# Final RMS norm tail: sums of squares gathered in one PSUM bank, square roots taken straight from PSUM, sample row split off, output column split moved

A Trainium2 kernel in raw Bass, reviewed for correctness before it was run.

## The reference

~~~python
import jax, jax.numpy as jnp
from jax import lax
import numpy as np
D_MODEL = 1024
BATCH = 1
SEQ = 256
DEPTH = 2
DEC_BATCH = 8
DEC_SEQ = 1
PAST_LEN = 256
PAGE_SIZE = 128
N_HEADS = 8
HEAD_DIM = D_MODEL // N_HEADS
QKV_W = N_HEADS * HEAD_DIM
IDX_HEADS = 4
IDX_DIM = 64
TOPK_MAX = 256
IDX_Q_BLOCK = 64
ROPE_THETA = 10000.0
IDX_SCALE = (IDX_DIM * IDX_HEADS) ** -0.5
ATTN_IN_W = 3 * QKV_W + IDX_HEADS * IDX_DIM + IDX_DIM + IDX_HEADS
ATTN_SPLITS = (QKV_W, 2 * QKV_W, 3 * QKV_W, 3 * QKV_W + IDX_HEADS * IDX_DIM,
               3 * QKV_W + IDX_HEADS * IDX_DIM + IDX_DIM)
LRU_WIDTH = D_MODEL
LRU_BLOCKS = 8
LRU_BLOCK_W = LRU_WIDTH // LRU_BLOCKS
RG_C = 8.0
REC_CONV_W = 4
D_FF = 2816
FFN_CONV_W = 3
RMS_EPS = 1e-6
N_ATTN_LAYERS = (DEPTH + 1) // 2
N_REC_LAYERS = DEPTH // 2
kernel_name = "dsa_rglru_convffn_hybrid_step"
def rmsnorm(x, g):
    xf = x.astype(jnp.float32)
    y = xf * lax.rsqrt(jnp.mean(xf * xf, axis=-1, keepdims=True) + RMS_EPS) * g.astype(jnp.float32)
    return y.astype(x.dtype)
def rope(x, pos):
    d = x.shape[-1]
    half = d // 2
    inv = ROPE_THETA ** (-jnp.arange(half, dtype=jnp.float32) * 2.0 / d)
    ang = pos.astype(jnp.float32)[:, None] * inv[None, :]
    cos = jnp.cos(ang)[None, :, None, :]
    sin = jnp.sin(ang)[None, :, None, :]
    xf = x.astype(jnp.float32)
    x1, x2 = xf[..., :half], xf[..., half:]
    return jnp.concatenate([x1 * cos - x2 * sin, x2 * cos + x1 * sin], axis=-1).astype(x.dtype)
def causal_dwconv(x, buf, w, b):
    width = w.shape[0]
    t = x.shape[1]
    xp = jnp.concatenate([buf.astype(x.dtype), x], axis=1)
    y = b + sum(xp[:, k:k + t] * w[k] for k in range(width))
    return y, xp[:, -(width - 1):]
def attn_project(a, pos, w_in):
    bsz, t, _ = a.shape
    q, k, v, qi, ki, wi = jnp.split(a @ w_in, ATTN_SPLITS, axis=-1)
    q = rope(q.reshape(bsz, t, N_HEADS, HEAD_DIM), pos)
    k = rope(k.reshape(bsz, t, N_HEADS, HEAD_DIM), pos)
    v = v.reshape(bsz, t, N_HEADS, HEAD_DIM)
    qi = rope(qi.reshape(bsz, t, IDX_HEADS, IDX_DIM), pos)
    ki = rope(ki[:, :, None, :], pos)[:, :, 0]
    return q, k, v, qi, ki, wi
def indexer_topk(qi, wi, ki, q_pos, n_keys, topk):
    s = jnp.einsum('bqhd,bsd->bqhs', qi, ki, preferred_element_type=jnp.float32)
    score = jnp.einsum('bqhs,bqh->bqs', jax.nn.relu(s), wi.astype(jnp.float32)) * IDX_SCALE
    causal = jnp.arange(n_keys)[None, :] <= q_pos[:, None]
    score = jnp.where(causal[None], score, -jnp.inf)
    _, idx = lax.top_k(score, topk)
    valid = idx <= q_pos[None, :, None]
    return idx, valid
def sparse_attend(q, k_sel, v_sel, valid):
    logits = jnp.einsum('bqhd,bqkhd->bqhk', q, k_sel, preferred_element_type=jnp.float32) * (HEAD_DIM ** -0.5)
    logits = jnp.where(valid[:, :, None, :], logits, -jnp.inf)
    p = jax.nn.softmax(logits, axis=-1)
    return jnp.einsum('bqhk,bqkhd->bqhd', p.astype(v_sel.dtype), v_sel)
def dsa_prompt(q, k, v, qi, ki, wi):
    bsz, s = q.shape[:2]
    topk = min(TOPK_MAX, s // 4)
    nb = s // IDX_Q_BLOCK
    gather = jax.vmap(lambda src, ib: src[ib])
    def blk(args):
        qb, qib, wib, start = args
        q_pos = start + jnp.arange(IDX_Q_BLOCK)
        idx, valid = indexer_topk(qib, wib, ki, q_pos, s, topk)
        return sparse_attend(qb, gather(k, idx), gather(v, idx), valid)
    to_blocks = lambda t: jnp.moveaxis(t.reshape(bsz, nb, IDX_Q_BLOCK, *t.shape[2:]), 1, 0)
    out = lax.map(blk, (to_blocks(q), to_blocks(qi), to_blocks(wi), jnp.arange(nb) * IDX_Q_BLOCK))
    return jnp.moveaxis(out, 0, 1).reshape(bsz, s, N_HEADS, HEAD_DIM)
def dsa_sample(q, k_new, v_new, qi, ki_new, wi, pool_k, pool_v, pool_ki, layer, page_table):
    db, t = q.shape[:2]
    past = page_table.shape[1] * PAGE_SIZE
    n_keys = past + t
    topk = min(TOPK_MAX, n_keys // 4)
    ki_past = pool_ki[layer, page_table].reshape(db, past, IDX_DIM)
    ki_all = jnp.concatenate([ki_past.astype(ki_new.dtype), ki_new], axis=1)
    q_pos = past + jnp.arange(t)
    idx, valid = indexer_topk(qi, wi, ki_all, q_pos, n_keys, topk)
    in_past = idx < past
    pidx = jnp.minimum(idx, past - 1)
    phys = jnp.take_along_axis(page_table, (pidx // PAGE_SIZE).reshape(db, -1), axis=1).reshape(idx.shape)
    off = pidx % PAGE_SIZE
    nidx = jnp.clip(idx - past, 0, t - 1)
    gather = jax.vmap(lambda src, ib: src[ib])
    def pick(pool, new):
        old = pool[layer, phys, off].astype(new.dtype)
        return jnp.where(in_past[..., None, None], old, gather(new, nidx))
    return sparse_attend(q, pick(pool_k, k_new), pick(pool_v, v_new), valid)
def block_diag(x, w):
    xb = x.reshape(*x.shape[:-1], LRU_BLOCKS, LRU_BLOCK_W)
    return jnp.einsum('btnc,ncd->btnd', xb, w).reshape(x.shape)
def rglru_mixer(a, conv_buf, h0, w_in, w_conv, b_conv, w_ga, b_ga, w_gx, b_gx, lam, w_out):
    gate, xb = jnp.split(a @ w_in, 2, axis=-1)
    xc, new_buf = causal_dwconv(xb, conv_buf, w_conv, b_conv)
    r = jax.nn.sigmoid((block_diag(xc, w_ga) + b_ga).astype(jnp.float32))
    ig = jax.nn.sigmoid((block_diag(xc, w_gx) + b_gx).astype(jnp.float32))
    log_a = -RG_C * r * jax.nn.softplus(-lam.astype(jnp.float32))
    a_t = jnp.exp(log_a)
    b_t = jnp.sqrt(-jnp.expm1(2.0 * log_a)) * ig * xc.astype(jnp.float32)
    def step(h, ab):
        h = ab[0] * h + ab[1]
        return h, h
    h_last, hs = lax.scan(step, h0.astype(jnp.float32), (jnp.swapaxes(a_t, 0, 1), jnp.swapaxes(b_t, 0, 1)))
    hs = jnp.swapaxes(hs, 0, 1).astype(a.dtype)
    y = (jax.nn.gelu(gate) * hs) @ w_out
    return y, new_buf, h_last.astype(a.dtype)
def conv_ffn(a, buf, w_up, w_conv, b_conv, w_down):
    gate, val = jnp.split(a @ w_up, 2, axis=-1)
    gate_c, new_buf = causal_dwconv(gate, buf, w_conv, b_conv)
    return (jax.nn.gelu(gate_c) * val) @ w_down, new_buf
def setup_inputs(seed: int = 0) -> dict:
    key = jax.random.key(seed)
    ks = jax.random.split(key, 32)
    n_pages = PAST_LEN // PAGE_SIZE
    n_used = DEC_BATCH * n_pages
    n_phys = n_used + max(1, n_used // 4)
    f32 = jnp.float32
    nrm = lambda k, shape, scale: jax.random.normal(k, shape, f32) * scale
    lru_base = jax.random.uniform(ks[21], (N_REC_LAYERS, LRU_WIDTH), f32, 0.9, 0.999)
    return {
        "x_prompt": nrm(ks[0], (BATCH, SEQ, D_MODEL), 1.0),
        "x_sample": nrm(ks[1], (DEC_BATCH, DEC_SEQ, D_MODEL), 1.0),
        "cache_k": nrm(ks[2], (N_ATTN_LAYERS, n_phys, PAGE_SIZE, N_HEADS, HEAD_DIM), 1.0),
        "cache_v": nrm(ks[3], (N_ATTN_LAYERS, n_phys, PAGE_SIZE, N_HEADS, HEAD_DIM), 1.0),
        "cache_kidx": nrm(ks[4], (N_ATTN_LAYERS, n_phys, PAGE_SIZE, IDX_DIM), 1.0),
        "state_lru_h": nrm(ks[5], (N_REC_LAYERS, DEC_BATCH, LRU_WIDTH), 0.5),
        "state_lru_conv": nrm(ks[6], (N_REC_LAYERS, DEC_BATCH, REC_CONV_W - 1, LRU_WIDTH), 1.0),
        "state_ffn_conv": nrm(ks[7], (DEPTH, DEC_BATCH, FFN_CONV_W - 1, D_FF), 1.0),
        "page_table": jax.random.permutation(ks[8], n_phys)[:n_used].reshape(DEC_BATCH, n_pages).astype(jnp.int32),
        "norm_mix": 1.0 + nrm(ks[9], (DEPTH, D_MODEL), 0.02),
        "norm_ffn": 1.0 + nrm(ks[10], (DEPTH, D_MODEL), 0.02),
        "norm_final": 1.0 + nrm(ks[11], (D_MODEL,), 0.02),
        "w_attn_in": nrm(ks[12], (N_ATTN_LAYERS, D_MODEL, ATTN_IN_W), D_MODEL ** -0.5),
        "w_attn_out": nrm(ks[13], (N_ATTN_LAYERS, QKV_W, D_MODEL), QKV_W ** -0.5),
        "w_rec_in": nrm(ks[14], (N_REC_LAYERS, D_MODEL, 2 * LRU_WIDTH), D_MODEL ** -0.5),
        "w_rec_conv": nrm(ks[15], (N_REC_LAYERS, REC_CONV_W, LRU_WIDTH), REC_CONV_W ** -0.5),
        "b_rec_conv": nrm(ks[16], (N_REC_LAYERS, LRU_WIDTH), 0.01),
        "w_gate_a": nrm(ks[17], (N_REC_LAYERS, LRU_BLOCKS, LRU_BLOCK_W, LRU_BLOCK_W), LRU_BLOCK_W ** -0.5),
        "b_gate_a": nrm(ks[18], (N_REC_LAYERS, LRU_WIDTH), 0.01),
        "w_gate_x": nrm(ks[19], (N_REC_LAYERS, LRU_BLOCKS, LRU_BLOCK_W, LRU_BLOCK_W), LRU_BLOCK_W ** -0.5),
        "b_gate_x": nrm(ks[20], (N_REC_LAYERS, LRU_WIDTH), 0.01),
        "lru_lambda": jnp.log(lru_base) - jnp.log1p(-lru_base),
        "w_rec_out": nrm(ks[22], (N_REC_LAYERS, LRU_WIDTH, D_MODEL), LRU_WIDTH ** -0.5),
        "w_ffn_up": nrm(ks[23], (DEPTH, D_MODEL, 2 * D_FF), D_MODEL ** -0.5),
        "w_ffn_conv": nrm(ks[24], (DEPTH, FFN_CONV_W, D_FF), FFN_CONV_W ** -0.5),
        "b_ffn_conv": nrm(ks[25], (DEPTH, D_FF), 0.01),
        "w_ffn_down": nrm(ks[26], (DEPTH, D_FF, D_MODEL), D_FF ** -0.5),
    }
def reference(x_prompt, x_sample, cache_k, cache_v, cache_kidx, state_lru_h, state_lru_conv, state_ffn_conv,
              page_table, norm_mix, norm_ffn, norm_final, w_attn_in, w_attn_out, w_rec_in, w_rec_conv,
              b_rec_conv, w_gate_a, b_gate_a, w_gate_x, b_gate_x, lru_lambda, w_rec_out, w_ffn_up,
              w_ffn_conv, b_ffn_conv, w_ffn_down):
    bsz, s, _ = x_prompt.shape
    db, t, _ = x_sample.shape
    past = page_table.shape[1] * PAGE_SIZE
    pos_p = jnp.arange(s)
    pos_s = past + jnp.arange(t)
    hp, hs = x_prompt, x_sample
    kp, vp, kip, ksm, vsm, kism = [], [], [], [], [], []
    lhp, lcp, lhs, lcs = [], [], [], []
    fcp, fcs = [], []
    for i in range(DEPTH):
        j = i // 2
        ap = rmsnorm(hp, norm_mix[i])
        asm = rmsnorm(hs, norm_mix[i])
        if i % 2 == 0:
            q, k, v, qi, ki, wi = attn_project(ap, pos_p, w_attn_in[j])
            o = dsa_prompt(q, k, v, qi, ki, wi)
            hp = hp + o.reshape(bsz, s, QKV_W) @ w_attn_out[j]
            kp.append(k); vp.append(v); kip.append(ki)
            q, k, v, qi, ki, wi = attn_project(asm, pos_s, w_attn_in[j])
            o = dsa_sample(q, k, v, qi, ki, wi, cache_k, cache_v, cache_kidx, j, page_table)
            hs = hs + o.reshape(db, t, QKV_W) @ w_attn_out[j]
            ksm.append(k); vsm.append(v); kism.append(ki)
        else:
            rec = (w_rec_in[j], w_rec_conv[j], b_rec_conv[j], w_gate_a[j], b_gate_a[j],
                   w_gate_x[j], b_gate_x[j], lru_lambda[j], w_rec_out[j])
            o, cb, hl = rglru_mixer(ap, jnp.zeros((bsz, REC_CONV_W - 1, LRU_WIDTH), ap.dtype),
                                    jnp.zeros((bsz, LRU_WIDTH), ap.dtype), *rec)
            hp = hp + o
            lhp.append(hl); lcp.append(cb)
            o, cb, hl = rglru_mixer(asm, state_lru_conv[j], state_lru_h[j], *rec)
            hs = hs + o
            lhs.append(hl); lcs.append(cb)
        ffn = (w_ffn_up[i], w_ffn_conv[i], b_ffn_conv[i], w_ffn_down[i])
        o, fb = conv_ffn(rmsnorm(hp, norm_ffn[i]), jnp.zeros((bsz, FFN_CONV_W - 1, D_FF), hp.dtype), *ffn)
        hp = hp + o
        fcp.append(fb)
        o, fb = conv_ffn(rmsnorm(hs, norm_ffn[i]), state_ffn_conv[i], *ffn)
        hs = hs + o
        fcs.append(fb)
    y_prompt = rmsnorm(hp, norm_final)
    y_sample = rmsnorm(hs, norm_final)
    new_k_prompt = jnp.stack(kp)
    new_v_prompt = jnp.stack(vp)
    new_kidx_prompt = jnp.stack(kip)
    new_k_sample = jnp.stack(ksm)
    new_v_sample = jnp.stack(vsm)
    new_kidx_sample = jnp.stack(kism)
    lru_h_prompt = jnp.stack(lhp)
    lru_conv_prompt = jnp.stack(lcp)
    lru_h_sample = jnp.stack(lhs)
    lru_conv_sample = jnp.stack(lcs)
    ffn_conv_prompt = jnp.stack(fcp)
    ffn_conv_sample = jnp.stack(fcs)
    return (y_prompt, y_sample, new_k_prompt, new_v_prompt, new_kidx_prompt, new_k_sample, new_v_sample,
            new_kidx_sample, lru_h_prompt, lru_conv_prompt, lru_h_sample, lru_conv_sample,
            ffn_conv_prompt, ffn_conv_sample)
_drawn_inputs = setup_inputs
def setup_inputs(seed=0):
    import zlib
    import numpy as np
    out = dict(_drawn_inputs(seed))
    spreads = {}
    factors = {'norm_final': 7.991, 'b_gate_a': 25.861, 'b_gate_x': 8.0, 'b_ffn_conv': 7.291}
    for name, (base, spread) in spreads.items():
        noise = np.random.default_rng([zlib.crc32(name.encode()), seed]).standard_normal(out[name].shape)
        drawn = base * np.exp(spread * noise) if base else spread * noise
        out[name] = __import__('jax').numpy.asarray(drawn.astype(out[name].dtype))
    for name, factor in factors.items():
        out[name] = (out[name] * factor).astype(out[name].dtype)
    return out
~~~

## The kernel before

This version passed the check below.

Parts that the change does not touch are left out, as marked.

~~~python
from contextlib import ExitStack
import concourse.bass as bass
from concourse import mybir
ALU = mybir.AluOpType
ACT = mybir.ActivationFunctionType
AX = mybir.AxisListType
F32 = mybir.dt.float32
F16 = mybir.dt.float16
I32 = mybir.dt.int32
U32 = mybir.dt.uint32
P = 128
D = 1024
DC = D // P
TP = 256
NS = 8
T = TP + NS
H = 8
PAST = 256
PAGE = 128
IH, ID = 4, 64
TOPK = 64
DFF = 2816
FC = DFF // P
WSCALE = 512.0
INV = 1.0 / WSCALE
SCALE = float(P) ** -0.5
IDX_SCALE = float(ID * IH) ** -0.5
EPS = 1e-6
RG_C = 8.0
OUT_OF_REACH = -1.0e30
TAKEN = -3.0e38
SLOTS = 4
ORDER = ("i0 i1 w0 q0 q1 q2 q3 q4 q5 v0 v1 q6 q7 v2 v3 v4 v5 "
         "k0 k1 k2 k3 k4 k5 k6 k7 v6 v7").split()
KIND = [(name[0], int(name[1])) for name in ORDER]
U_W = ORDER.index("w0")
U_K = [ORDER.index(f"k{h}") for h in range(H)]
U_V = [ORDER.index(f"v{h}") for h in range(H)]
U_OUT = len(ORDER)
U_UP = (U_OUT + DC, U_OUT + 6 * DC + 2 * FC)
U_DOWN = (U_UP[0] + 2 * FC, U_UP[1] + 2 * FC)
U_XB = U_DOWN[0] + 2 * DC
U_GATE = U_XB + DC
U_ROUT = U_GATE + DC
DOWN_HALF = FC // 2
EARLY = DC
OWN_HOME = [*range(U_OUT + SLOTS, U_OUT + DC), *range(U_XB, U_XB + EARLY), *range(U_XB + EARLY + SLOTS, U_ROUT + SLOTS)]
RAW_V = U_V[2:6]
SPLIT_AT = {u: u - SLOTS for u in range(SLOTS, U_OUT + SLOTS) if u not in RAW_V}
LG = 21
SAMPLE_STEP = 27
HEADS_AHEAD = SAMPLE_STEP - LG - 4
LAST_STEP = LG + 5 + 7
INSIDE = 26
VALUES_AT = 18
TURN_K = (19, 20, 21, 22, 23, 24, 25, 26)
TURN_V = (11, 12, 14, 15, 16, 17, 27, 28)
TURNS = sorted([(TURN_V[h], "v", h) for h in range(H)] + [(TURN_K[h], "k", h) for h in range(H)])
ROW_CONV_STATE = 0
ROW_H0 = 24
ROW_CONV_W = 32
ROW_CONV_B, ROW_GA_B, ROW_GX_B, ROW_LAMBDA = 36, 37, 38, 39
ROWS_REC = 40
REC_GROUP, FFN_GROUP = 120, 110
NORM_ROW = (0, 2, 1, 3)
WARM = 14
FROW_STATE, FROW_W, FROW_B, ROWS_FFN = 0, 16, 19, 20
CA_IDENT, CA_IOTA = 0, P
CA_COSH, CA_SINH, CA_COSI, CA_SINI, CA_W = (P + 1 + i * T for i in range(5))
CB_PAIR, CB_REP, CB_SAME, CB_HEAD, CB_W = 0, 512, 544, 552, 616
# ... lines 71 to 121 left out
def build(nc, a, o):
    with ExitStack() as ctx:
        def sb(name, shape, dt=F32):
            return ctx.enter_context(nc.sbuf_tensor(name, shape, dt))
        def sem(name):
            return ctx.enter_context(nc.semaphore(name))
# ... lines 128 to 260 left out
        xb = area1[:, 7392:7392 + 2 * T].rearrange("p (b t) -> p b t", b=2)
        wordsH = zH[:, DC:FC, :].rearrange("p c t -> p (c t)")
        wordsL = zL[:, DC:FC, :].rearrange("p c t -> p (c t)")
        def pair(tensor, at):
            return [tensor[:, at + i * D // 2:at + (i + 1) * D // 2].bitcast(F16) for i in range(2)]
        homes = dict(zip(OWN_HOME, [
            pair(area1, 0), pair(area1, D), pair(area1, 2 * D), pair(area1, 3 * D),
            pair(area1, 4 * T), pair(area1, DC * T), pair(area2, 0), pair(area2, DC * T),
            pair(area2, 4 * T), pair(area2, (DC + 4) * T), pair(area1, 2 * DC * T), pair(area1, 2 * DC * T + D),
            pair(scratch, 2048), pair(scratch, 2048 + D), pair(area3, DC * T), [wordsH[:, 0:D], wordsL[:, 0:D]],
            [wordsH[:, D:2 * D], wordsL[:, D:2 * D]], [wordsH[:, 2 * D:3 * D], wordsL[:, 2 * D:3 * D]], pair(ca, CA_COSH),
            [area3[:, DC * T + D:DC * T + D + D // 2].bitcast(F16), cf[:].rearrange("p r n -> p (r n)").bitcast(F16)]]))
        def halves_of(u):
            if u in homes:
                return [half.rearrange("p (c n) -> p c n", c=DC) for half in homes[u]]
            n, cols = shape(u)
            return [half[:, u % 4, 0:n, 0:cols] for half in (w_hi, w_lo)]
        acc = ctx.enter_context(nc.psum_tensor("acc", [P, SLOTS, 512], F32))
        misc = ctx.enter_context(nc.psum_tensor("misc", [P, 4, 512], F32))
        A, B, C, E = (misc[:, i, :] for i in range(4))
        AB = misc[:, 0:2, :]
        fin_bank = (E, C, acc[:, 0, :])
        ident = ca[:, CA_IDENT:CA_IDENT + P]
        loaded = [sem(f"loaded{s}") for s in range(SLOTS)]
        hi_done, lo_done = sem("hi_done"), sem("lo_done")
        unit_done = sem("unit_done")
        acc_read = sem("acc_read")
        act_kept, raw_in = sem("act_kept"), sem("raw_in")
        x_in = [sem(f"x_in{i}") for i in range(2)]
        xs_in, const_in, nrm_in, prm_in, pt_in = sem("xs_in"), sem("const_in"), sem("nrm_in"), sem("prm_in"), sem("pt_in")
        pages_in = sem("pages_in")
        rope_i_in, rope_h_in, cb_in = sem("rope_i_in"), sem("rope_h_in"), sem("cb_in")
        f_in = [sem(f"f_in{i}") for i in range(2)]
        g_in, gfin_in = sem("g_in"), sem("gfin_in")
        ss_act, ss_dve, r0tok_done = sem("ss_act"), sem("ss_dve"), sem("r0tok_done")
        xn0, xn1, s_turned, x_turned = sem("xn0"), sem("xn1"), sem("s_turned"), sem("x_turned")
        xg_done, xs_split, x_kept = sem("xg_done"), sem("xs_split"), sem("x_kept")
        rdiag_done, r0_mm, r0_kept = sem("rdiag_done"), sem("r0_mm"), sem("r0_kept")
        prm_turned, prm_kept, prm_ready = sem("prm_turned"), sem("prm_kept"), sem("prm_ready")
        fprm_turned, fprm_kept, pre_done = sem("fprm_turned"), sem("fprm_kept"), sem("pre_done")
        sq_done, ss_done = sem("sq_done"), sem("ss_done")
        rms_sum, rms_root, rinv_done, r0z_done = sem("rms_sum"), sem("rms_root"), sem("rinv_done"), sem("r0z_done")
        a_hi, a_lo = sem("a_hi"), sem("a_lo")
# ... lines 304 to 315 left out
        gidx_done, kx_turned, kx_kept = sem("gidx_done"), sem("kx_turned"), sem("kx_kept")
        kx_in = sem("kx_in")
        kg_in = [sem(f"kg_in{i}") for i in range(4)]
        vg_in = [sem(f"vg_in{i}") for i in range(4)]
        qz_zero = sem("qz_zero")
        ss_mm, ss_relu, sc_mm = sem("ss_mm"), sem("ss_relu"), sem("sc_mm")
        phys_done, phys_turned, gix_done = sem("phys_done"), sem("phys_turned"), sem("gix_done")
        st_kept, st_turned, smp_kept = sem("st_kept"), sem("st_turned"), sem("smp_kept")
        q_turned, qb_read = sem("q_turned"), sem("qb_read")
        kv_turned, kv_kept = sem("kv_turned"), sem("kv_kept")
        sl_turned, nprod_done, smx_done, sexp_done = (
            sem(n) for n in ("sl_turned", "nprod_done", "smx_done", "sexp_done"))
        sp_turned, pb_done, so_mm, so_diff, so_exp, so_done, so_hi = (
            sem(n) for n in ("sp_turned", "pb_done", "so_mm", "so_diff", "so_exp", "so_done", "so_hi"))
        lg_mm, lg_max, p_exp, p_rcp, p_norm, p_turned, p_kept, o_mm, o_hi, o_lo = (
            sem(n) for n in ("lg_mm", "lg_max", "p_exp", "p_rcp", "p_norm", "p_turned", "p_kept", "o_mm", "o_hi", "o_lo"))
        xc_part, xc_full = sem("xc_part"), sem("xc_full")
        gate_mm, gate_tanh, gate_ab, ix_done, bq_done, b_root, b_full, hs_done = (
            sem(n) for n in ("gate_mm", "gate_tanh", "gate_ab", "ix_done", "bq_done", "b_root", "b_full", "hs_done"))
        ggelu, h_added, y_full, y_hi, y_lo = (sem(n) for n in ("ggelu", "h_added", "y_full", "y_hi", "y_lo"))
        rt_copied, rt_turned, rt_kept = sem("rt_copied"), sem("rt_turned"), sem("rt_kept")
        yt_turned, yt_sq, yt_sum, yt_kept, fin_sum, fin_root, fin_r = (
            sem(n) for n in ("yt_turned", "yt_sq", "yt_sum", "yt_kept", "fin_sum", "fin_root", "fin_r"))
        yt_full = [sem(f"yt_full{i}") for i in range(3)]
        sp_exp = sem("sp_exp")
        def blocks(w):
            return w.rearrange("(c p) n -> p c n", p=P)
        w_in = blocks(a["w_attn_in"][0])
        w_out = blocks(a["w_attn_out"][0])
        w_rin = blocks(a["w_rec_in"][0])
        w_rout = blocks(a["w_rec_out"][0])
        w_up = [blocks(a["w_ffn_up"][i]) for i in range(2)]
        w_down = [blocks(a["w_ffn_down"][i]) for i in range(2)]
        Q0 = 3 * D
        stores = [0]
        def roped_home(kind, n):
            if kind == "i":
                return qiT[:, n, :], P
            if kind == "w":
                return kiT[0:ID, :], ID
            return (qT if kind == "q" else kT)[:, n, :], P
        block = ctx.enter_context(nc.Block())
        @block.sync
        def _(sp):
            def load(u, w, at, first=0):
                n, cols = shape(u)
                place = place_in_line(u)
                if place >= SLOTS:
                    sp.wait_ge(lo_done, place - SLOTS + 1)
                sp.dma_start(stage[:, place % 4, 0:n, 0:cols], w[:, first:first + n, at:at + cols]).then_inc(loaded[place % 4], 16)
            def load_in(u):
                kind, n = KIND[u]
# ... lines 368 to 445 left out
                for s in range(NS):
                    r = (s + 2) % 5 * FC
                    store(o["ffn_conv_sample"][layer, s, 1].rearrange("(c p) -> c p", p=P), trow[r:r + FC, (s + 2) // 5, :], f_stored)
            ffn(0)
            for n in range(EARLY, 2 * DC):
                load_rin(U_XB + n)
                if n == EARLY + 3:
                    ffn_state(0)
            for n in range(DC):
                load(U_ROUT + n, w_rout, n * P)
            sp.wait_ge(y_lo, DC)
            sp.dma_start(gfin, a["norm_final"].rearrange("(a d) -> a d", a=1).partition_broadcast(P)).then_inc(gfin_in, 16)
            ffn(1)
            sp.wait_ge(rt_kept, 2)
            store(o["lru_conv_prompt"][0, 0].rearrange("k (c p) -> (k c) p", p=P), trow[0:3 * DC, 2, :])
            for s in range(NS):
                store(o["lru_conv_sample"][0, s, 2].rearrange("(c p) -> c p", p=P), trow[(3 + s) * DC:(4 + s) * DC, 2, :])
            store(o["lru_h_prompt"][0, 0].rearrange("(c p) -> c p", p=P), trow[0:DC, 3, :])
            store(o["lru_h_sample"][0].rearrange("s (c p) -> (s c) p", p=P), trow[DC:9 * DC, 3, :])
            ffn_state(1)
            for half in range(2):
                cols = slice(half * D // 2, (half + 1) * D // 2)
                for t in (1, 0):
                    sp.wait_ge(yt_full[t], half + 1)
                    store(o["y_prompt"][0, t * P:(t + 1) * P, cols], ytok[:, t, cols])
            sp.wait_ge(yt_full[2], 1)
            store(o["y_sample"].rearrange("s a d -> (s a) d"), ysmp)
            copies = 3
            sp.wait_ge(stored, 16 * (stores[0] + copies))
            sp.wait_ge(kv_stored, 16 * 6)
            sp.wait_ge(f_stored, 16 * 18)
        @block.scalar
        def _(act):
            def hi(u):
                n, cols = shape(u)
                s, rounds = place_in_line(u) % 4, place_in_line(u) // 4
                act.wait_ge(loaded[s], 16 * rounds + 16)
                if units_before_home_is_free(u):
                    act.wait_ge(unit_done, units_before_home_is_free(u))
                if u == U_OUT + SLOTS:
                    act.wait_ge(qb_read, 4)
                if u == U_XB + EARLY + SLOTS + 2:
                    act.wait_ge(kv_stored, 16 * 6)
                nc.scalar.activation(halves_of(u)[0], stage[:, s, 0:n, 0:cols], ACT.Copy, scale=WSCALE).then_inc(hi_done, 1)
                for x in beside(u):
                    hi(x)
            def chunk_high(k, c):
# ... lines 493 to 497 left out
                g = NORM_ROW[k] * DC + c
                nc.scalar.activation(aH[:, c, :], hT[:, c, :], ACT.Copy, scale=gcol[:, g:g + 1]).then_inc(a_hi, 1)
            def chunk_square(k, c):
                if c == 1 and k > 1:
# ... lines 502 to 505 left out
            def norm_root(k):
                act.wait_ge(rms_sum, k)
                nc.scalar.activation(root[:], E[:, 0:T], ACT.Sqrt, scale=WSCALE * WSCALE / D).then_inc(rms_root, 1)
            act.dma_start(ca[:, 0:CA_COSH], a["const_a"][:, 0:CA_COSH]).then_inc(const_in, 16)
            act.dma_start(xsmp, a["x_sample"].rearrange("s a d -> (s a) d")).then_inc(xs_in, 16)
            act.dma_start(ptc[:], a["page_table"].rearrange("s g -> (s g)").unsqueeze(1).to_broadcast([2 * NS, 8]),
                          allow_slow_non_contiguous=True).then_inc(pages_in, 16)
            act.dma_start(blkc[:], a["const_a"][0:8, CA_IOTA:CA_IOTA + 1].unsqueeze(0).to_broadcast([2 * NS, 8, 1]),
                          allow_slow_non_contiguous=True).then_inc(pages_in, 16)
            act.dma_start(pt8[:], a["page_table"]).then_inc(pt_in, 16)
            nc.scalar.preload_act_table(ACT.Sqrt)
# ... lines 517 to 522 left out
            act.wait_ge(ss_dve, 1)
            nc.scalar.activation(rms[:], ss[:], ACT.Sqrt, bias=epsc[:, 0:1], scale=1.0 / D).then_inc(rms_root, 1)
            act.wait_ge(r0tok_done, 1)
            nc.scalar.activation(xtok[:, 0, :], xtok[:, 0, :], ACT.Copy, scale=r0tok[:, 0:1]).then_inc(xn0, 1)
            hi(0)
            act.wait_ge(s_turned, 1)
            nc.scalar.copy(gcol[:], acc[:, 1, 0:5 * DC]).then_inc(x_kept, 1)
            act.wait_ge(x_kept, 1)
            for c in range(DC):
                act.wait_ge(x_turned, c // 2 + 1)
                nc.scalar.activation(aH[:, c, 0:TP], misc[:, c // 2, c % 2 * TP:(c % 2 + 1) * TP], ACT.Copy,
                                     scale=gcol[:, c:c + 1]).then_inc(a_hi, 1)
                if c == 3:
                    act.wait_ge(xg_done, 1)
                    nc.scalar.activation(aH[:, :, TP:T], xg[:], ACT.Copy).then_inc(xs_split, 1)
            for u in (1, 2, 3):
                hi(u)
            nc.scalar.copy(hT[:, :, TP:T], acc[:, 3, 0:DC * NS].rearrange("p (c s) -> p c s", c=DC)).then_inc(x_kept, 1)
            for b in range(4):
                act.wait_ge(a_lo, 2 * b + 2)
# ... lines 543 to 546 left out
            def exp_scores(h):
                for t in range(2):
                    act.wait_ge(lg_max, 2 * h + t + 1)
                    part = slice(0, P) if t == 0 else slice(P, 384)
                    nc.scalar.activation(lg[:, h % 2, part], lg[:, h % 2, part], ACT.Exp, bias=nmx[:, h % 2, t:t + 1],
                                         scale=-1.0, accum_out=psum_e[:, h % 2, t:t + 1]).then_inc(p_exp, 1)
            def keep_pT(h):
                act.wait_ge(p_turned, h + 1)
# ... lines 555 to 582 left out
            def keep_v(u):
# ... lines 584 to 588 left out
                nc.scalar.activation(vnew[:, h, :], acc[:, u % 4, TP:T], ACT.Copy, scale=INV)
                nc.scalar.activation(vT[:, h % 2, :], acc[:, u % 4, 0:T], ACT.Copy, scale=INV).then_inc(v_read, 1)
            def after_heads(u):
                for n, (at, _, _) in enumerate(TURNS):
# ... lines 593 to 600 left out
            for u in range(LAST_STEP + 1):
                if u == 3:
                    act.wait_ge(unit_done, U_W + 1)
                    nc.scalar.copy(wiT[:], acc[ID:ID + IH, U_W % 4, 0:T]).then_inc(wi_kept, 1)
                if u == 5:
                    act.wait_ge(wi_turned, 1)
                    nc.scalar.copy(kitok[:], E[:, 64:192].rearrange("p (t d) -> p t d", t=2)).then_inc(ki_kept, 1)
                    nc.scalar.copy(kismp[:], E[0:NS, 192:256]).then_inc(ki_kept, 1)
                    nc.scalar.activation(wtok[:], E[:, 0:8].rearrange("p (t h) -> p t h", t=2), ACT.Copy,
                                         scale=IDX_SCALE * INV).then_inc(ki_kept, 1)
                    nc.scalar.activation(wrep[:], E[0:32, 16:24], ACT.Copy, scale=IDX_SCALE * INV).then_inc(ki_kept, 1)
                    act.wait_ge(idx_mm, 1)
                    for b in range(2):
# ... lines 614 to 778 left out
            def final_square(c):
# ... lines 780 to 782 left out
                act.wait_ge(ss_done, 3 * (DC - 1) + max(c - 1, 0))
                nc.scalar.activation(sq[:, c % 2, :], hT[:, c, :], ACT.Square).then_inc(yt_sq, 1)
            out_rounds(U_OUT, 1)
            act.wait_ge(fprm_kept, 2)
            up(0)
            down(0)
            for i in range(2 * DC):
# ... lines 790 to 802 left out
                if i in (9, 12):
                    q = slice(0, 4) if i == 9 else slice(4, DC)
                    act.wait_ge(gate_ab, 2 * q.stop)
                    nc.scalar.activation(bq[:, q, :], bq[:, q, :], ACT.Sqrt, scale=0.25).then_inc(b_root, 1)
                if i == 13:
                    act.wait_ge(acc_read, before(U_GATE) + 4)
                    nc.scalar.activation(gateT[:, 0:4, :], gateT[:, 0:4, :], ACT.Gelu_apprx_tanh).then_inc(ggelu, 1)
                    hi(U_ROUT + SLOTS)
                    hi(U_ROUT + SLOTS + 1)
                if i >= 14:
                    if i == 15:
                        act.wait_ge(acc_read, before(U_GATE) + 7)
                        nc.scalar.activation(gateT[:, 4:7, :], gateT[:, 4:7, :], ACT.Gelu_apprx_tanh).then_inc(ggelu, 1)
                        hi(U_ROUT + SLOTS + 2)
                    act.wait_ge(y_full, i - 13)
                    nc.scalar.activation(zH[:, i - 14, :], y32[:, (i - 14) % 4, :], ACT.Copy).then_inc(y_hi, 1)
            act.wait_ge(acc_read, before(U_GATE) + 8)
            nc.scalar.activation(gateT[:, 7, :], gateT[:, 7, :], ACT.Gelu_apprx_tanh).then_inc(ggelu, 1)
            for n in range(2, DC):
                act.wait_ge(y_full, n + 1)
                nc.scalar.activation(zH[:, n, :], y32[:, n % 4, :], ACT.Copy).then_inc(y_hi, 1)
                if n == 3:
                    hi(U_ROUT + SLOTS + 3)
            out_rounds(U_ROUT, 3)
            act.wait_ge(rt_turned, 2)
            nc.scalar.copy(trow[0:11 * DC, 2, :], A[0:11 * DC, 0:P]).then_inc(rt_kept, 1)
            nc.scalar.copy(trow[0:9 * DC, 3, :], A[0:9 * DC, P:2 * P]).then_inc(rt_kept, 1)
            up(1)
            down(1)
            act.wait_ge(fin_sum, 1)
            nc.scalar.activation(rfin[:], rfin[:], ACT.Sqrt).then_inc(fin_root, 1)
            act.wait_ge(fin_r, 1)
            for half in range(2):
                cols = slice(half * D // 2, (half + 1) * D // 2)
                nc.scalar.activation(ytok[:, 0, cols], ytok[:, 0, cols], ACT.Copy, scale=rfin[:, 0:1]).then_inc(yt_full[0], 1)
        @block.vector
        def _(dve):
            steps = Steps(dve, dve_step)
            v = nc.vector
            def lo(u):
                n, cols = shape(u)
                high, low = halves_of(u)
                dve.wait_ge(hi_done, place_in_line(u) + 1)
                v.scalar_tensor_tensor(low, stage[:, place_in_line(u) % 4, 0:n, 0:cols], WSCALE, high,
                                       ALU.mult, ALU.subtract).then_inc(lo_done, 1)
                for x in beside(u):
                    lo(x)
            def chunk_rest(k, c):
                dve.wait_ge(a_hi, DC * k + c + 1)
                g = NORM_ROW[k] * DC + c
                v.scalar_tensor_tensor(aL[:, c, :], hT[:, c, :], gcol[:, g:g + 1], aH[:, c, :], ALU.mult,
                                       ALU.subtract).then_inc(a_lo, 1)
            def norm_inverse(k):
                dve.wait_ge(rms_root, k + 1)
                v.reciprocal(rinv[:], root[:]).then_inc(rinv_done, 1)
                dve.wait_ge(rinv_done, k)
            dve.wait_ge(ones_set, 1)
# ... lines 860 to 862 left out
            dve.wait_ge(rms_root, 1)
            v.reciprocal(r0tok[:], rms[:]).then_inc(r0tok_done, 1)
            dve.wait_ge(r0tok_done, 1)
            v.tensor_scalar(xtok[:, 1, :], xtok[:, 1, :], r0tok[:, 1:2], None, ALU.mult).then_inc(xn1, 1)
# ... lines 867 to 889 left out
            def softplus():
                dve.wait_ge(sp_exp, 1)
                steps.done(v.tensor_scalar(spl[:, 3, :], spl[:, 1, :], 2.0, None, ALU.add)); steps.wait()
                steps.done(v.reciprocal(spl[:, 3, :], spl[:, 3, :])); steps.wait()
                steps.done(v.tensor_tensor(spl[:, 3, :], spl[:, 3, :], spl[:, 1, :], ALU.mult)); steps.wait()
                steps.done(v.tensor_tensor(spl[:, 4, :], spl[:, 3, :], spl[:, 3, :], ALU.mult)); steps.wait()
# ... lines 896 to 906 left out
            def rope(u):
# ... lines 908 to 912 left out
                v.tensor_tensor(rot[0:rows_n, r % 2, :], rot[0:rows_n, r % 2, :], sin[0:rows_n, :], ALU.mult)
                v.tensor_tensor(dst, acc[0:rows_n, s, 0:T], cos[0:rows_n, :], ALU.mult).then_inc(acc_read, 1)
            def small(ins):
                steps.done(ins); steps.wait()
# ... lines 917 to 920 left out
            def score_second(heads_):
                for ih in heads_:
                    small(v.scalar_tensor_tensor(score[:, P:384], relu1[:, ih, :], wtok[:, 1, ih:ih + 1],
                                                 score[:, P:384] if ih else mask, ALU.mult, ALU.add))
            def take_merged(first, rounds):
                for r in range(first, first + rounds):
                    small(v.max(top8[:], mscore[:]))
# ... lines 928 to 938 left out
            def sums(h):
                dve.wait_ge(p_exp, 2 * h + 2)
                v.reciprocal(prcp[:, h % 2, :], psum_e[:, h % 2, :]).then_inc(p_rcp, 1)
            def o_low(h):
                dve.wait_ge(o_hi, h + 1)
# ... lines 944 to 1131 left out
            def up(layer):
# ... lines 1133 to 1141 left out
                for j in range(FC):
# ... lines 1143 to 1147 left out
                    if j >= 2:
                        dve.wait_ge(tail_copied, n - 1)
                        dve.wait_ge(tapped, n - 1)
                    v.tensor_tensor(gs[:, p, :], acc[:, u % 4, 0:T], rinv[:], ALU.mult).then_inc(acc_read, 1)
                    if j == 0:
                        lo(u + 5)
# ... lines 1154 to 1174 left out
            def down(layer):
                r0 = U_DOWN[layer]
                for n in range(DC):
# ... lines 1178 to 1181 left out
                    dve.wait_ge(unit_done, u + 2)
                    v.scalar_tensor_tensor(hT[:, n, :], acc[:, u % 4, 0:T], INV, hT[:, n, :], ALU.mult, ALU.add).then_inc(acc_read, 2)
                    if layer == 0:
                        chunk_rest(2, n)
# ... lines 1186 to 1193 left out
            def final_keep(c):
                dve.wait_ge(yt_turned, c + 1)
                if c == 0:
                    dve.wait_ge(gfin_in, 16)
                cols = slice(c * P, (c + 1) * P)
                v.tensor_tensor(ytok[:, :, cols], misc[:, c % 2, 0:TP].rearrange("p (t d) -> p t d", t=2),
                                gfin[:, cols].unsqueeze(1).to_broadcast([P, 2, P]), ALU.mult)
                v.tensor_tensor(ysmp[:, cols], misc[0:NS, c % 2, TP:TP + P], gfin[0:NS, cols], ALU.mult).then_inc(yt_kept, 1)
            out_rounds(U_OUT, 1)
            dve.wait_ge(pre_done, 2)
# ... lines 1204 to 1245 left out
            for i in range(2 * DC):
# ... lines 1247 to 1253 left out
                if i < DC:
                    if i >= 2:
                        dve.wait_ge(xc_full, i - 1)
                        dve.wait_ge(rt_copied, i - 1)
                    v.tensor_tensor(xb[:, i % 2, :], acc[:, u % 4, 0:T], rinv[:], ALU.mult).then_inc(acc_read, 1)
                else:
                    v.tensor_tensor(gateT[:, i - DC, :], acc[:, u % 4, 0:T], rinv[:], ALU.mult).then_inc(acc_read, 1)
                if 1 <= i <= DC:
                    taps(i - 1)
                if i < DC:
                    lo(u + EARLY + 4)
                if 5 <= i < DC + 5:
                    b_part(i - 5)
                if 10 <= i < 14:
                    scan(i - 10)
                if i == 14:
                    mix(0)
                    scan(4)
                    scan(5)
            mix_rest(1)
            mix(2)
            for n in range(3, DC):
                if n in (5, 6):
                    scan(n + 1)
                mix(n)
                mix_rest(n - 1)
            mix_rest(DC - 1)
            lo(U_ROUT + SLOTS)
            out_rounds(U_ROUT, 3)
            up(1)
            down(1)
            final_keep(DC - 1)
            dve.wait_ge(yt_sum, 1)
            for t in range(3):
                n = NS if t == 2 else P
                ins = v.tensor_scalar(rfin[0:n, t:t + 1], fin_bank[t][0:n, 0:1], 1.0 / D, None, ALU.mult)
            ins.then_inc(fin_sum, 1)
            dve.wait_ge(fin_root, 1)
            v.reciprocal(rfin[:], rfin[:]).then_inc(fin_r, 1)
            dve.wait_ge(fin_r, 1)
            for half in range(2):
                cols = slice(half * D // 2, (half + 1) * D // 2)
                v.tensor_scalar(ytok[:, 1, cols], ytok[:, 1, cols], rfin[:, 1:2], None, ALU.mult).then_inc(yt_full[1], 1)
            v.tensor_scalar(ysmp, ysmp, rfin[0:NS, 2:3], None, ALU.mult).then_inc(yt_full[2], 1)
        @block.tensor
        def _(pe):
            t_ = nc.tensor
            def bank_free(u):
                if u >= SLOTS:
                    if u - SLOTS in U_V:
                        pe.wait_ge(v_read, KIND[u - SLOTS][1] + 1)
                    else:
                        pe.wait_ge(acc_read, evicted(u - SLOTS))
            def unit_raw(u, between):
                weights = raw_v[:, RAW_V.index(u)]
                pe.wait_ge(raw_in, 16 * len(RAW_V))
                pe.wait_ge(act_kept, DC + 1)
                bank_free(u)
                for c in range(DC):
                    ins = t_.matmul(acc[:, u % 4, 0:T], weights[:, c, :], x32[c], start=c == 0, stop=c == DC - 1)
                    if between and c < DC - 1:
                        between(2 * c)
                ins.then_inc(unit_done, 1)
            def unit(u, xH, xL, bank=None, first=True, last=True, x0=0, ready=None, rest_ready=None, between=None):
                n, cols = shape(u)
                if u in RAW_V:
# ... lines 1320 to 1327 left out
                for c in range(n):
                    if rest_ready and c == n - 1:
# ... lines 1330 to 1332 left out
                        rest_ready(c)
                        t_.matmul(out, high[:, c, :], xL[:, x0 + c, :], start=False, stop=True).then_inc(unit_done, 1)
                        return
                    if ready:
# ... lines 1337 to 1362 left out
            def norm_sum(k):
                pe.wait_ge(ss_done, (DC - 1) * k)
                t_.matmul(E[:, 0:T], ones[:], sqsum[:], start=True, stop=False)
                pe.wait_ge(sq_done, DC * k)
                t_.matmul(E[:, 0:T], ones[:], sq[:, (DC - 1) % 2, :], start=False, stop=True).then_inc(rms_sum, 1)
            def high_ready(k):
                return lambda c: pe.wait_ge(a_hi, DC * k + c + 1)
# ... lines 1370 to 1374 left out
            pe.wait_ge(nrm_in, 16 * 3)
            t_.transpose(acc[:, 1, 0:5 * DC], nrow, ident[0:5 * DC, 0:5 * DC]).then_inc(s_turned, 1)
            pe.wait_ge(xn1, 1)
            for c in range(DC):
# ... lines 1379 to 1409 left out
            def head_logits(h):
# ... lines 1411 to 1415 left out
                t_.matmul(C[:, 0:P], qT[:, h, 0:P], kT[:, h, 0:P], start=True, stop=True)
                t_.matmul(C[:, P:384], qT[:, h, P:TP], kT[:, h, 0:TP], start=True, stop=True).then_inc(lg_mm, 1)
            def turn_p(h):
                pe.wait_ge(p_norm, 2 * h + 2)
# ... lines 1420 to 1424 left out
            def head_out(h):
# ... lines 1426 to 1430 left out
                t_.matmul(B[:, 0:TP], vtok[:, 0, hc], pT[:, h % 2, 0:TP], start=True, stop=False)
                t_.matmul(B[:, P:TP], vtok[:, 1, hc], pT[:, h % 2, TP:384], start=False, stop=True).then_inc(o_mm, 1)
            def heads_of_step(u):
                for n, (at, _, _) in enumerate(TURNS):
# ... lines 1435 to 1455 left out
            def index_products():
# ... lines 1457 to 1463 left out
                t_.transpose(E[0:NS, 192:256], kiT[0:ID, TP:T], ident[0:ID, 0:ID])
                t_.matmul(E[0:32, 16:24], cb[0:IH, CB_REP:CB_REP + 32], wiT[:, TP:T], start=True, stop=True).then_inc(wi_turned, 1)
                pe.wait_ge(ki_twice, 1)
                for ih in range(IH):
# ... lines 1468 to 1478 left out
            def turn_picked():
                pe.wait_ge(prm_kept, 1)
                pe.wait_ge(mask_set, 6)
                pe.wait_ge(phys_done, 1)
                t_.matmul(C[:, 0:P], of_sample[:], pf, start=True, stop=True).then_inc(phys_turned, 1)
            def turn_weights():
                pe.wait_ge(smx_done, 1)
# ... lines 1486 to 1518 left out
            for u in range(2, U_OUT + 1):
# ... lines 1520 to 1558 left out
                if u == 8:
                    pe.wait_ge(ss_relu, 1)
                    pe.wait_ge(wblk_done, 1)
                    t_.matmul(B[0:NS, 0:PAST + 1], wblk[:], sR[:], start=True, stop=True).then_inc(sc_mm, 1)
                if u == 11:
                    pe.wait_ge(f_in[0], 16 * 6)
# ... lines 1565 to 1569 left out
                if u == 18:
                    pe.wait_ge(act_kept, DC + 4)
                    pe.wait_ge(rdiag_done, 1)
                    for t in range(2):
                        t_.matmul(E[:, t * P:(t + 1) * P], ones[:], rdiag[:, t, :], start=True, stop=True)
                    t_.matmul(E[:, TP:T], ones[0:NS, :], rdiag[0:NS, 2, 0:NS], start=True, stop=True).then_inc(r0_mm, 1)
                if u != INSIDE:
                    heads_of_step(u)
# ... lines 1578 to 1584 left out
                if u == 25:
                    for j in range(4):
                        t_.matmul(E[:, 128:192], ones[:], pb[:, j].rearrange("p h s -> p (h s)"), start=j == 0, stop=j == 3)
                    pe.wait_ge(nprod_done, 1)
                    t_.matmul(E[:, 264:328], ones[:], nprod[:], start=True, stop=True).then_inc(so_mm, 1)
            def out_ready(c):
                if 1 <= c <= LG + 3 + H - U_OUT:
                    heads_of_step(U_OUT + c)
                pe.wait_ge(o_lo, max(lows(c), HEADS_AHEAD + 1))
            def turn_ftail(layer):
                pe.wait_ge(tail_copied, FC * (layer + 1))
                cols = ftail[:].rearrange("p r c -> p (r c)")
                for g in range(2):
                    ins = t_.transpose(C[0:FFN_GROUP, g * P:(g + 1) * P], cols[:, g * FFN_GROUP:(g + 1) * FFN_GROUP], ident)
                ins.then_inc(tail_turned, 1)
            def turn_out(c):
                pe.wait_ge(acc_read, before(U_DOWN[1]) + 2 * c + 2)
                if c >= 2:
                    pe.wait_ge(yt_kept, c - 1)
                t_.transpose(misc[:, c % 2, 0:P], hT[:, c, 0:P], ident)
                t_.transpose(misc[:, c % 2, P:TP], hT[:, c, P:TP], ident)
                t_.transpose(misc[0:NS, c % 2, TP:TP + P], hT[:, c, TP:T], ident).then_inc(yt_turned, 1)
            def final_sums(squares, first):
                for t in range(3):
                    n = NS if t == 2 else P
                    ins = t_.matmul(fin_bank[t][0:n, 0:1], squares[:, t * P:t * P + n], ones[:, 0:1], start=first, stop=not first)
                if not first:
                    ins.then_inc(yt_sum, 1)
            def ffn(layer):
                k = 2 * layer + 1
                u0 = U_UP[layer]
                for u in range(u0, u0 + 2 * FC):
                    if u == u0 + 1:
                        unit_low_last(u)
                    else:
                        unit(u, aH, aL, ready=high_ready(k) if u == u0 else None, rest_ready=a_ready(k) if u == u0 else None)
                    if u == u0 + 1:
                        norm_sum(k)
                u0 = U_DOWN[layer]
                for n in range(DC):
                    for half in range(2):
                        u = u0 + 2 * n + half
                        unit(u, zH, zL, bank=(u0 + 2 * n) % 4, first=half == 0, last=half == 1, x0=half * DOWN_HALF,
                             ready=(lambda c: pe.wait_ge(z_lo, FC * layer + half * DOWN_HALF + c + 1)) if n == 0 else None)
                    if n == 0:
                        turn_ftail(layer)
                    if n and layer == 1:
                        turn_out(n - 1)
            units_together(U_OUT, SLOTS, zH, zL, out_ready)
# ... lines 1634 to 1672 left out
            turn_out(DC - 1)
            pe.wait_ge(yt_sq, DC)
            final_sums(sq[:, (DC - 1) % 2, :], False)
        @block.gpsimd
        def _(pool):
# ... lines 1678 to 1698 left out
            g.memset(rfin[:], 1.0)
            g.memset(ones[:], 1.0).then_inc(ones_set, 1)
            g.memset(qz[:], 0.0).then_inc(qz_zero, 1)
            pool.wait_ge(pages_in, 32)
# ... lines 1703 to 1812 left out
_INS = ["x_prompt", "x_sample", "cache_k", "cache_v", "cache_kidx", "state_lru_h", "state_lru_conv", "state_ffn_conv",
# ... lines 1814 to 1816 left out
_OUTS = [("y_prompt", (1, TP, D)), ("y_sample", (NS, 1, D)), ("new_k_prompt", (1, 1, TP, H, P)),
# ... lines 1818 to 1846 left out
def kernel(**inputs):
# ... lines 1848 to 1853 left out
    for name, x in [(n, inputs[n]) for n in _INS] + list(constants().items()):
        x = _np.ascontiguousarray(x)
        arrays[f"in_{name}"] = x
        ins[name] = nc.dram_tensor(f"in_{name}", x.shape, _mybir.dt.from_np(x.dtype), kind="ExternalInput").ap()
    for name, shape in _OUTS:
        outs[name] = nc.dram_tensor(f"out_{name}", shape, F32, kind="ExternalOutput").ap()
# ... lines 1860 to 1863 left out
~~~

## The change

The change shortens the serial tail after the last feed-forward layer. The three column sums of squares now share bank E, and ScalarE takes the square root directly from PSUM with `scale=1.0 / D`, so the VectorE scaling step and its semaphore go away. The two prompt token blocks get their root and reciprocal first, and the eight sample rows follow behind them. The final prompt rows are cut at a quarter of their columns instead of a half, so that the first output store can start sooner.

~~~diff
--- before.py
+++ after.py
@@ -278,9 +278,9 @@
         acc = ctx.enter_context(nc.psum_tensor("acc", [P, SLOTS, 512], F32))
         misc = ctx.enter_context(nc.psum_tensor("misc", [P, 4, 512], F32))
         A, B, C, E = (misc[:, i, :] for i in range(4))
         AB = misc[:, 0:2, :]
-        fin_bank = (E, C, acc[:, 0, :])
+        final_cut = (0, D // 4, D)
         ident = ca[:, CA_IDENT:CA_IDENT + P]
         loaded = [sem(f"loaded{s}") for s in range(SLOTS)]
         hi_done, lo_done = sem("hi_done"), sem("lo_done")
         unit_done = sem("unit_done")
@@ -333,10 +333,10 @@
         gate_mm, gate_tanh, gate_ab, ix_done, bq_done, b_root, b_full, hs_done = (
             sem(n) for n in ("gate_mm", "gate_tanh", "gate_ab", "ix_done", "bq_done", "b_root", "b_full", "hs_done"))
         ggelu, h_added, y_full, y_hi, y_lo = (sem(n) for n in ("ggelu", "h_added", "y_full", "y_hi", "y_lo"))
         rt_copied, rt_turned, rt_kept = sem("rt_copied"), sem("rt_turned"), sem("rt_kept")
-        yt_turned, yt_sq, yt_sum, yt_kept, fin_sum, fin_root, fin_r = (
-            sem(n) for n in ("yt_turned", "yt_sq", "yt_sum", "yt_kept", "fin_sum", "fin_root", "fin_r"))
+        yt_turned, yt_sq, yt_sum, yt_kept, fin_root, fin_r = (
+            sem(n) for n in ("yt_turned", "yt_sq", "yt_sum", "yt_kept", "fin_root", "fin_r"))
         yt_full = [sem(f"yt_full{i}") for i in range(3)]
         sp_exp = sem("sp_exp")
         def blocks(w):
             return w.rearrange("(c p) n -> p c n", p=P)
@@ -463,9 +463,9 @@
             store(o["lru_h_prompt"][0, 0].rearrange("(c p) -> c p", p=P), trow[0:DC, 3, :])
             store(o["lru_h_sample"][0].rearrange("s (c p) -> (s c) p", p=P), trow[DC:9 * DC, 3, :])
             ffn_state(1)
             for half in range(2):
-                cols = slice(half * D // 2, (half + 1) * D // 2)
+                cols = slice(final_cut[half], final_cut[half + 1])
                 for t in (1, 0):
                     sp.wait_ge(yt_full[t], half + 1)
                     store(o["y_prompt"][0, t * P:(t + 1) * P, cols], ytok[:, t, cols])
             sp.wait_ge(yt_full[2], 1)
@@ -828,13 +828,15 @@
             nc.scalar.copy(trow[0:11 * DC, 2, :], A[0:11 * DC, 0:P]).then_inc(rt_kept, 1)
             nc.scalar.copy(trow[0:9 * DC, 3, :], A[0:9 * DC, P:2 * P]).then_inc(rt_kept, 1)
             up(1)
             down(1)
-            act.wait_ge(fin_sum, 1)
-            nc.scalar.activation(rfin[:], rfin[:], ACT.Sqrt).then_inc(fin_root, 1)
+            act.wait_ge(yt_sum, 1)
+            nc.scalar.activation(rfin[:, 0:2], E[:, 0:2], ACT.Sqrt, scale=1.0 / D).then_inc(fin_root, 1)
+            act.wait_ge(yt_sum, 2)
+            nc.scalar.activation(rfin[0:NS, 2:3], E[0:NS, 2:3], ACT.Sqrt, scale=1.0 / D).then_inc(fin_root, 1)
             act.wait_ge(fin_r, 1)
             for half in range(2):
-                cols = slice(half * D // 2, (half + 1) * D // 2)
+                cols = slice(final_cut[half], final_cut[half + 1])
                 nc.scalar.activation(ytok[:, 0, cols], ytok[:, 0, cols], ACT.Copy, scale=rfin[:, 0:1]).then_inc(yt_full[0], 1)
         @block.vector
         def _(dve):
             steps = Steps(dve, dve_step)
@@ -1282,19 +1284,17 @@
             out_rounds(U_ROUT, 3)
             up(1)
             down(1)
             final_keep(DC - 1)
-            dve.wait_ge(yt_sum, 1)
-            for t in range(3):
-                n = NS if t == 2 else P
-                ins = v.tensor_scalar(rfin[0:n, t:t + 1], fin_bank[t][0:n, 0:1], 1.0 / D, None, ALU.mult)
-            ins.then_inc(fin_sum, 1)
             dve.wait_ge(fin_root, 1)
-            v.reciprocal(rfin[:], rfin[:]).then_inc(fin_r, 1)
+            v.reciprocal(rfin[:, 0:2], rfin[:, 0:2]).then_inc(fin_r, 1)
+            dve.wait_ge(fin_root, 2)
+            v.reciprocal(rfin[0:NS, 2:3], rfin[0:NS, 2:3]).then_inc(fin_r, 1)
             dve.wait_ge(fin_r, 1)
             for half in range(2):
-                cols = slice(half * D // 2, (half + 1) * D // 2)
+                cols = slice(final_cut[half], final_cut[half + 1])
                 v.tensor_scalar(ytok[:, 1, cols], ytok[:, 1, cols], rfin[:, 1:2], None, ALU.mult).then_inc(yt_full[1], 1)
+            dve.wait_ge(fin_r, 2)
             v.tensor_scalar(ysmp, ysmp, rfin[0:NS, 2:3], None, ALU.mult).then_inc(yt_full[2], 1)
         @block.tensor
         def _(pe):
             t_ = nc.tensor
@@ -1606,11 +1606,12 @@
                 t_.transpose(misc[0:NS, c % 2, TP:TP + P], hT[:, c, TP:T], ident).then_inc(yt_turned, 1)
             def final_sums(squares, first):
                 for t in range(3):
                     n = NS if t == 2 else P
-                    ins = t_.matmul(fin_bank[t][0:n, 0:1], squares[:, t * P:t * P + n], ones[:, 0:1], start=first, stop=not first)
-                if not first:
-                    ins.then_inc(yt_sum, 1)
+                    ins = t_.matmul(E[0:n, t:t + 1], squares[:, t * P:t * P + n], ones[:, 0:1], start=first and t == 0, stop=not first,
+                                    skip_group_check=True)
+                    if not first and t:
+                        ins.then_inc(yt_sum, 1)
             def ffn(layer):
                 k = 2 * layer + 1
                 u0 = U_UP[layer]
                 for u in range(u0, u0 + 2 * FC):
~~~

## The check

The check is the build for the chip, then a run in the instruction-level simulator with its race detector on. The run must end, and the outputs must be finite and agree with the reference within bounds. The ways it can end:

A. it passes
B. a data race: two accesses to the same memory (SBUF, PSUM or DRAM) that nothing orders, a PSUM bank conflict among them
C. a semaphore race: a wait that different increments can meet, or an increment or clear that is not ordered with a wait and can change what the wait sees
D. deadlock or hang: instructions wait on each other for ever, whether the build finds the cycle, the simulator stops, or the run times out
E. NaN or inf turns up in an output or on the way
F. wrong values: finite, but they differ from the reference by more than the check allows
G. a read of memory that was never written or still holds another tile's data, or an access out of bounds
H. the build refuses the kernel: no space, an operand or instruction that the hardware rules do not allow, or a check of the builder such as low-precision accumulation
I. the chip stops the program with an error

## The review, before the run

**Accumulation in E.** The first call of `final_sums` sets `start` only at `t == 0`. That matmul writes all 128 partitions, so it clears the written-bits of bank E in all four quadrants. The `t == 1` and `t == 2` matmuls then find clear bits in columns 1 and 2 and overwrite the stale `norm_sum` values. The second call never sets `start`, so all three columns add. This is the "first_mm only on the first matmul in the bank" idiom of the Trainium skill's PSUM page, with disjoint columns. Between the two calls the visible PE code issues only `turn_out`, which uses banks 0 and 1 of `misc`, so nothing clears E's bits midway. `skip_group_check=True` covers the group check.

**E against its earlier reader.** `norm_root(3)` read `E[:, 0:T]`. The previous version already wrote E here for `t == 0`, so that order exists and is unchanged.

**Bank E at the end (least trusted).** In the second call the increments come from `if not first and t: ins.then_inc(yt_sum, 1)`. The count becomes 1 after the `t == 1` matmul and 2 after the `t == 2` matmul.

ScalarE does `act.wait_ge(yt_sum, 1)` and then reads `E[:, 0:2]` on partitions 0 to 127. At that moment PE is free to run the `t == 2` matmul, which writes `E[0:NS, 2:3]`, partitions 0 to 7. No semaphore orders that write against that read. `act.wait_ge(yt_sum, 2)` comes only after the first activation has been issued, and PE waits for nothing between `t == 1` and `t == 2`.

The bytes are disjoint: columns 0 and 1 against column 2. The bank and quadrant 0 are shared. The skill's PSUM page says a TensorE write and a ScalarE read of one bank and quadrant collide even at disjoint columns, and asks for guarding by bank.

The old code had three separate banks, `fin_bank = (E, C, acc[:, 0, :])`, and a single increment after the last matmul. Other visible tails, such as `turn_out`, `turn_ftail`, the `wi_turned` group and the `so_mm` group, increment only on the last write to the bank. This place breaks that habit.

**Semaphore counts.** `fin_root` is raised twice, by ScalarE only, in order; VectorE waits for 1 and then 2. `fin_r` is raised twice, by VectorE only; ScalarE waits for 1, VectorE for 1 and later 2. `yt_sum` has one producer and one visible consumer. `fin_sum` has no visible user left. No cycle appears: PE needs `yt_sq`, ScalarE needs `yt_sum`, VectorE needs `fin_root`, and ScalarE's copies need `fin_r`.

**rfin.** ScalarE's second root writes `rfin[0:NS, 2:3]` while VectorE may invert `rfin[:, 0:2]`. The bytes are disjoint and SBUF has no bank rule here. The GpSimd `memset` of `rfin` comes before `ones_set`, which VectorE waits for; that order reaches ScalarE through VectorE's `acc_read`, PE and `yt_sum`. Rows 8 and up of column 2 are no longer read.

**ytok and ysmp.** `final_keep(DC - 1)` precedes the first reciprocal on VectorE, so `fin_r >= 1` covers ScalarE's in-place scaling of `ytok[:, 0, cols]`. `ysmp` waits for `fin_r >= 2`.

**Stores.** `final_cut = (0, 256, 1024)` is used identically by SP, ScalarE and VectorE. The two slices cover all 1024 columns, with two `yt_full` increments per prompt block and the same number of stores.

**Numerics.** `Sqrt(scale * sum)` with scale 1/1024 equals the old multiply followed by Sqrt. Omitting a bias here is unchanged. The sums are positive, so NaN is not expected.

**What decides it.** If the race detector judges PSUM by bank, the early `yt_sum` increment is reported. If it judges only by bytes, or only by real overlap in time, the version passes, since the values are otherwise right.

A 0.30, B 0.60, C 0.01, D 0.01, E 0.01, F 0.03, G 0.01, H 0.02, I 0.01

Forecast: B

## The result

The version failed with a data race.

~~~text
PsumBankConflict: PSUM bank conflict (core 0): Activation READ(misc) and the earlier PE WRITE(misc) both use PSUM bank 7, partitions 0-31, and nothing orders them: the earlier instruction is PE instruction #4828 and engine Activation is only synchronized with PE instructions through #4827. Two engines may not access one 2048-byte PSUM bank within the same 32-partition quadrant at the same time, reads included and whether or not their bytes overlap (here partitions 0-7 on PE and 0-127 on Activation): the bank is one single-ported RAM per partition and the hardware does not arbitrate. On trn2 the NEFF runs to completion and NRT reports TRAINIUM_NC_ERROR_TYPE_PSUM_COLLISION (NRT_EXEC_COMPLETED_WITH_ERR, code 1004), a colliding read can return corrupted data and a colliding Activation or DVE write is mostly dropped; measured for every pairing of a PE write, an Activation read or write and a DVE read or write in one block, clean across quadrants and across banks. Order the two with a semaphore wait, or put them on different banks. (neuron-cc's scheduler fences such pairs, in a pass concourse does not run; Tile serializes the accesses to each PSUM bank.)
Prior Instruction I-9051 :  PE Matmult out=[dt.float32@misc_set+1538:[[2048, 8], [1, 1]]] in=[dt.float32@ones_set:[[128, 128], [1, 1]], dt.float32@sq_set+520:[[528, 128], [1, 8]]] start_tensor_calc=False stop_tensor_calc=True tile_size=(128, 32) tile_position=(0, 0)  update:S[yt_sum]++1
Current Instruction I-1829 : ACT Activation wait:S[yt_sum]>=1 out=[dt.float32@rfin_set:[[3, 128], [1, 2]]] in=[dt.float32@misc_set+1536:[[2048, 128], [1, 2]], 0, 0.0009765625, 0] func=ActivationFunctionType.Sqrt  update:S[fin_root]++1
~~~

## The repair

A later version passed the same check. Against the failing version:

~~~diff
--- before.py
+++ after.py
@@ -826,19 +826,19 @@
             out_rounds(U_ROUT, 3)
             act.wait_ge(rt_turned, 2)
             nc.scalar.copy(trow[0:11 * DC, 2, :], A[0:11 * DC, 0:P]).then_inc(rt_kept, 1)
             nc.scalar.copy(trow[0:9 * DC, 3, :], A[0:9 * DC, P:2 * P]).then_inc(rt_kept, 1)
             up(1)
             down(1)
             act.wait_ge(yt_sum, 1)
             nc.scalar.activation(rfin[:, 0:2], E[:, 0:2], ACT.Sqrt, scale=1.0 / D).then_inc(fin_root, 1)
             act.wait_ge(yt_sum, 2)
-            nc.scalar.activation(rfin[0:NS, 2:3], E[0:NS, 2:3], ACT.Sqrt, scale=1.0 / D).then_inc(fin_root, 1)
+            nc.scalar.activation(rfin[0:NS, 2:3], acc[0:NS, 0, 0:1], ACT.Sqrt, scale=1.0 / D).then_inc(fin_root, 1)
             act.wait_ge(fin_r, 1)
             for half in range(2):
                 cols = slice(final_cut[half], final_cut[half + 1])
                 nc.scalar.activation(ytok[:, 0, cols], ytok[:, 0, cols], ACT.Copy, scale=rfin[:, 0:1]).then_inc(yt_full[0], 1)
         @block.vector
         def _(dve):
             steps = Steps(dve, dve_step)
             v = nc.vector
             def lo(u):
@@ -1601,19 +1601,20 @@
                 pe.wait_ge(acc_read, before(U_DOWN[1]) + 2 * c + 2)
                 if c >= 2:
                     pe.wait_ge(yt_kept, c - 1)
                 t_.transpose(misc[:, c % 2, 0:P], hT[:, c, 0:P], ident)
                 t_.transpose(misc[:, c % 2, P:TP], hT[:, c, P:TP], ident)
                 t_.transpose(misc[0:NS, c % 2, TP:TP + P], hT[:, c, TP:T], ident).then_inc(yt_turned, 1)
             def final_sums(squares, first):
                 for t in range(3):
                     n = NS if t == 2 else P
-                    ins = t_.matmul(E[0:n, t:t + 1], squares[:, t * P:t * P + n], ones[:, 0:1], start=first and t == 0, stop=not first,
+                    ins = t_.matmul(acc[0:n, 0, 0:1] if t == 2 else E[:, t:t + 1], squares[:, t * P:t * P + n], ones[:, 0:1],
+                                    start=first and t != 1, stop=not first,
                                     skip_group_check=True)
                     if not first and t:
                         ins.then_inc(yt_sum, 1)
             def ffn(layer):
                 k = 2 * layer + 1
                 u0 = U_UP[layer]
                 for u in range(u0, u0 + 2 * FC):
                     if u == u0 + 1:
                         unit_low_last(u)
~~~

## Which parts matter

Each of these was run through the same check:

- only the part of the repair at lines 835 to 835 (from `nc.scalar.activation(rfin[0:NS, 2:3], E[0:NS, 2:3], ACT.Sqrt, scale=1.`) of the failing version: failed with a data race, as before
- only the part of the repair at lines 1610 to 1610 (from `ins = t_.matmul(E[0:n, t:t + 1], squares[:, t * P:t * P + n], ones[:, `) of the failing version: gave wrong values ("output 0 (1, 256, 1024): relative error 3.138e-06 (under 2e-2 is asked for); farthest at (0, 65, 911): -10.501362800598145 for -10.5015230178833 / output 1 (8, 1, 1024): relative error 3.088e-02 (under 2e-2 is asked for); farthest at (6, 0, 108): -27.585575103759766 for -25.70957374572754 / output 2 (1, 1, 256, 8, 128): relative error 2.235e-06 (under 2e-2 is asked for); farthest at (0, 0, 232, 4, 7): -4.505713939666748 for -4.505739212036133")

## Why

**The fault.** It lies in the closing call of `final_sums`. Its three matmuls write `E[0:n, t:t + 1]`, all in one bank. The increment is guarded by `if not first and t:`, so `yt_sum` becomes 1 after the `t == 1` matmul and 2 after the `t == 2` matmul. ScalarE does `act.wait_ge(yt_sum, 1)` and then reads `E[:, 0:2]`. PE waits for nothing before it issues the `t == 2` matmul, and ScalarE waits for 2 only after that first read.

**Matching the message.** `E` is `misc[:, 3, :]`. The offset 1536 is 3 × 512, so the read at `misc_set+1536`, two columns on 128 partitions, is `E[:, 0:2]`. The write at `misc_set+1538` on 8 partitions is `E[0:NS, 2:3]`. Its moving and stationary operands agree with this. `sq_set+520` is 264 + 256, the sample columns of `sq[:, 1, :]`, which is the buffer that `final_sums(sq[:, (DC - 1) % 2, :], False)` names.

ScalarE is "only synchronized with PE instructions through #4827", the matmul that raised `yt_sum` to 1. Instruction #4828, the sample matmul, is not ordered with the read. The columns differ, but both accesses use bank 7 on partitions 0-31, and that is the unit of conflict. The version before had three banks in `fin_bank` and one increment after the last matmul.

**What the repair does.** It has two parts, and the runs show that both are needed.

- The matmul line sends the `t == 2` sum to `acc[0:n, 0, 0:1]`, as the old `fin_bank` did. Now PE writes bank `acc` 0 while ScalarE reads bank `E`, so the early wait is safe. `start=first and t != 1` gives the moved sum its own clear. `t == 1` still relies on the clear by `t == 0`, and the repaired version passes with that.
- The ScalarE line reads the sample sum from the new place, after `yt_sum` has reached 2.

With only the ScalarE line, PE still writes column 2 of `E`, and the race remains. With only the matmul line, the check gets as far as the values. The prompt output is right (3.138e-06) and the sample output is off by 3.088e-02, because ScalarE takes the root of `E[0:NS, 2:3]`, which the closing sums no longer write. That column most likely holds a value left by `norm_sum`, which writes `E[:, 0:T]`. Lines left out could have written it later.

This cures the fault, since the sample matmul no longer writes the bank that ScalarE reads after its first wait. Bank 0 of `acc` is not a `down(1)` target. `U_OUT` is 27, so `U_DOWN[1]` is 163, and `(u0 + 2 * n) % 4` gives only 3 and 1.

The moved column cut, the two-step `fin_root` and `fin_r`, and the removal of `fin_sum` are unchanged in the passing version. None of them is the fault by itself, though the first of the two roots is the read in the reported pair.

**Not settled.** Waiting for `yt_sum` at 2 before the first root should also order the pair, at the cost of the early start (not run). No run separates the new bank from the new `start` flag. Whether the failing version's values were right is not shown.

## On a chip

It could do harm: the Trainium skill's PSUM page says a TensorE write against a ScalarE read of one bank and quadrant raises a collision even at disjoint columns, ends with status 1004, and mostly gives the reader wrong data; the tool message names the same status and says that a colliding read can return corrupted data. The harm needs the two accesses to overlap in time, and nothing shown measures whether this one-column matmul and this short read would.

## The review in hindsight

The forecast of B was right, and it named the exact pair. The deciding step was counting `yt_sum` per matmul and asking what PE may still do at count 1: "At that moment PE is free to run the `t == 2` matmul, which writes `E[0:NS, 2:3]`". It then compared by bank and quadrant instead of by column, which is what the tool reported.

One weakness is that 0.30 went to passing, on the thought that the detector might judge "only by bytes, or only by real overlap in time". The hardware rule it had already cited is stated per bank and quadrant, so a detector that follows the rule could not judge only by bytes; as for overlap in time, the message objects that nothing orders the two.

Its judgement that column 1 can accumulate in `E` without its own `start` is supported by the repaired version, which keeps that arrangement and passes.

## What to carry to other kernels

When several small results are packed into one PSUM bank and a semaphore is raised before the last of them is written, list every later write to that bank and check that the early reader is ordered against it, even where the columns differ. Two ways to remove such a pair are to put the late result in another bank, with the other accesses to that bank checked in turn, or to raise the semaphore on the last write. When a result moves to another bank, move its reader: here, moving only the writer gave wrong values. Check also which start flag clears the written-bits at its new place, and that this flag does not clear the bits of a group still open in that bank and quadrant.
